# A change to a kernel

A Trainium2 kernel in raw Bass. Each change is traced through the code before it is run; then its result is given, and at the end why.

## The inputs

From the reference program:

~~~python
D_MODEL = 1024
BATCH = 1
SEQ = 256
DEPTH = 2
DEC_BATCH = 8
DEC_SEQ = 1
PAST_LEN = 2048
PAGE_SIZE = 128
MIX_WIDTH = D_MODEL
HG_WIDTH = 3 * D_MODEL // 8
HG_DK = 64
HG_DV = 64
HG_HEADS = HG_WIDTH // HG_DV
RET_WIDTH = 3 * D_MODEL // 8
RET_DV = 64
RET_HEADS = RET_WIDTH // RET_DV
RET_DK = RET_DV // 2
RET_QK = RET_HEADS * RET_DK
S5_WIDTH = MIX_WIDTH - HG_WIDTH - RET_WIDTH
S5_GROUP = 16
S5_GROUPS = S5_WIDTH // S5_GROUP
S5_STATE = 64
D_FF = 4 * D_MODEL
IN_WIDTH = 4 * HG_WIDTH + 2 * RET_QK + 2 * RET_WIDTH + S5_WIDTH
CHUNK = 16
ROPE_BASE = 10000.0
EPS = 1e-5
ALPHA = (2.0 * DEPTH) ** 0.25
BETA = (8.0 * DEPTH) ** -0.25
kernel_name = "hymba_hgrn2_retnet_s5_deepnorm_step"
~~~

The reference program's inputs, by name, type and shape:

~~~text
x_prompt: float32 [1, 256, 1024]
x_sample: float32 [8, 1, 1024]
state_hgrn: float32 [2, 8, 6, 64, 64]
state_ret: float32 [2, 8, 6, 32, 64]
state_s5_re: float32 [2, 8, 16, 64]
state_s5_im: float32 [2, 8, 16, 64]
w_in: float32 [2, 1024, 2944]
hgrn_lb_logits: float32 [2, 384]
hgrn_norm_w: float32 [2, 64]
ret_norm_w: float32 [2, 384]
s5_log_dt: float32 [2, 16]
s5_a_re: float32 [2, 16, 64]
s5_a_im: float32 [2, 16, 64]
s5_b_re: float32 [2, 16, 64, 16]
s5_b_im: float32 [2, 16, 64, 16]
s5_c_re: float32 [2, 16, 16, 64]
s5_c_im: float32 [2, 16, 16, 64]
s5_d: float32 [2, 256]
s5_glu_w: float32 [2, 256, 256]
s5_glu_b: float32 [2, 256]
w_out: float32 [2, 1024, 1024]
ln1_w: float32 [2, 1024]
ln1_b: float32 [2, 1024]
w_up: float32 [2, 1024, 4096]
w_down: float32 [2, 4096, 1024]
ln2_w: float32 [2, 1024]
ln2_b: float32 [2, 1024]
~~~

## The kernel

This version passes the check below. Parts that the changes do not touch are left out, as marked.

~~~python
from contextlib import ExitStack
import numpy as np
import concourse.bass as bass
from concourse import mybir
ALU = mybir.AluOpType
ACT = mybir.ActivationFunctionType
F32 = mybir.dt.float32
F32R = mybir.dt.float32r
U8 = mybir.dt.uint8
DEPTH = 2
D_MODEL = 1024
SEQ = 256
NSAMP = 8
PAST_LEN = 2048
T = SEQ + NSAMP
# ... lines 16 to 18 left out
HG_FT = HEADS * DV // 128
RET_DK = 32
S5_TILES = 8
# ... lines 22 to 28 left out
GELU_C0 = 2.0 * (2.0 / np.pi) ** 0.5
GELU_C1 = GELU_C0 * 0.044715
# ... lines 31 to 53 left out
PV = {}
# ... lines 55 to 62 left out
for _name, _n in (("ident", 128), ("head_mean", 128), ("model_mean", 128), ("cos", T), ("sin", T),
                  ("decay", HEADS * 256), ("k_decay", 512), ("gamma", 2), ("eps", 1), ("pair_sum", 2), ("quad_sum", 4), ("steps", S5_CHUNKS)):
# ... lines 65 to 67 left out
MATS = 512 + 512 + 512 + 512
PLAN = [{c: [] for c in range(N_CHUNKS)} for _ in range(DEPTH)]
def _plan(step, *names, layers=range(DEPTH)):
    for layer in layers:
        PLAN[layer][step] += names
# ... lines 73 to 79 stand in the diff
for _l in range(DEPTH):
# ... lines 81 to 97 stand in the diff
    _plan(17, ("ret_score", 2), ("ret_score", 3), layers=(_l,))
    _plan(18, ("tr_rv_sample",), ("tr_rk_sample",), ("tr_rv", 0), ("tr_rv", 1), ("ret_score", 4), ("ret_score", 5), layers=(_l,))
    _plan(17 + _s, ("hg_o_sample",), ("hg_o", 0), ("hg_o", 1), ("hg_o", 2), ("hg_state",), layers=(_l,))
    _plan(19 + _s, ("hg_ms", 0), ("hg_ms", 1), ("hg_ms", 2), layers=(_l,))
_plan(20, ("ret_kv", 0), ("ret_kv", 1), ("ret_o", 0), ("ret_o", 1), ("ret_o", 2), ("ret_state",))
_plan(21, ("ret_o_sample",))
_plan(22, ("ret_mu", 0), ("ret_mu", 1), ("ret_mu", 2))
_plan(23, ("ret_var", 0), ("ret_var", 1), ("ret_var", 2))
for _k in range(KT - 2):
    _plan(OUT0 + _k + 2, ("ln_mu_part", 0, _k))
    _plan(DOWN_B + 2 * _k + 3, ("ln_mu_part", 1, _k))
_plan(UP_A - 1, ("ln1_mu",), ("ln1_var",))
for _l in range(DEPTH - 1):
    _plan(TABLES_AT, *[("s5_tab_in", _l + 1, _t) for _t in range(4)], layers=(_l,))
    _plan(TABLES_AT + 1, *[("s5_tab_near", _l + 1, _h) for _h in range(2)], layers=(_l,))
_plan(N_CHUNKS - 1, ("ln2_mu",), ("ln2_var",))
UNIT_ORDER = [(_l, u) for _l in range(DEPTH) for c in range(N_CHUNKS) for u in PLAN[_l][c] if u[0] not in ("s5_out", "ln_mu_part")]
UNIT_AT = {u: n for n, u in enumerate(UNIT_ORDER)}
# ... lines 116 to 118 left out
def build(nc, xT, weights, vectors, matrices, constants, level_masks, state_hg, state_rt, state_s5,
          y_out, hg_p_out, rt_p_out, s5_p_out, hg_s_out, rt_s_out, s5_s_out):
    with ExitStack() as ctx:
        def sb(name, shape, dt=F32):
            return ctx.enter_context(nc.sbuf_tensor(name, shape, dt))
        def sem(name):
            return ctx.enter_context(nc.semaphore(name))
# ... lines 126 to 132 left out
        MIX = sb("MIX", [128, KT, T])
# ... lines 134 to 140 left out
        s5x0 = sb("s5x0", [128, DEPTH, 2, S5_TILES, NSAMP])
        Cs = sb("Cs", [128, S5_TILES, 32])
        s5xs = sb("s5xs", [128, 2, S5_TILES, NSAMP])
        s5fin = sb("s5fin", [128, 2, S5_TILES])
        par = sb("par", [128, 20, S5_TILES])
# ... lines 146 to 149 left out
        near = sb("near", [128, 2, HG_FT, 2, 128])
        V_tok = sb("V_tok", [128, 2, 2, 384])
        with ExitStack() as mixers:
            def msb(name, shape, dt=F32):
                return mixers.enter_context(nc.sbuf_tensor(name, shape, dt))
            scratch = msb("scratch", [128, 8448])
            Kg = msb("Kg", [128, HG_FT, T])
            Qg = msb("Qg", [128, HG_FT, T])
# ... lines 158 to 164 stand in the diff
        with ExitStack() as mlp:
            def fsb(name, shape, dt=F32):
                return mlp.enter_context(nc.sbuf_tensor(name, shape, dt))
            h_high = fsb("h_high", [128, FF_HALF, T], F32R)
            h_low = fsb("h_low", [128, FF_HALF, T], F32R)
            relu = fsb("relu", [128, 2, T])
            h_full = fsb("h_full", [128, 2, T])
        def flat(a, b):
            return scratch[:, a:b]
        tab_in = late[:, 0:2048].rearrange("p (j r n) -> p j r n", j=S5_TILES, r=2)
        tab_out = late[:, 2048:4608].rearrange("p (r j d c) -> p r j d c", r=2, j=S5_TILES, d=S5_STEP + 1)
        gates = late[:, 0:1584].rearrange("p (a b) -> p a b", a=6)
        v_own = late[0:NSAMP, 1584:2608].rearrange("p (a b) -> p a b", a=NSAMP)
        vs_tok = late[0:NSAMP, 4608:5376].rearrange("p (a b) -> p a b", a=2)
        ks_tok = late[0:NSAMP, 5376:6016]
# ... lines 180 to 185 stand in the diff
        qs_rt = flat(2048, 3072).rearrange("p (a b v) -> p a b v", a=2, b=NSAMP)
        qdec = [flat(3072 + 1536 * i, 3840 + 1536 * i).rearrange("p (a b) -> p a b", a=3) for i in range(2)]
        kdec = [flat(3840 + 1536 * i, 4608 + 1536 * i).rearrange("p (a b) -> p a b", a=3) for i in range(2)]
        level_space = flat(3072, 6144)
        qs_hg = flat(1536, 3072).rearrange("p (a b v) -> p a b v", a=3, b=NSAMP)
        RS = flat(6144, 8448).rearrange("p (a b) -> p a b", a=HEADS)
        head_sq = flat(4608, 4608 + 6 * T).rearrange("p (a b) -> p a b", a=6)
        swapped = X1[:, 0:2, :]
        sig_f, sig_n, gel = X1[:, 0:3, :], X1[:, 3:6, :], X1[:, 6:8, :]
        Gg = X1[:, 3:6, :].rearrange("p a b -> p (a b)")[:, 0:3 * SEQ].rearrange("p (a b) -> p a b", a=3)
        Vf, Y = MIX[:, 0:6, :], MIX[:, 6:8, :]
        sq0 = flat(KT * T, KT * T + T)
        sq_r = flat(KT * T + T, KT * T + 2 * T)
        sq = flat(0, KT * T).rearrange("p (a b) -> p a b", a=KT)
        def cv(name):
            a, n = CV[name]
            return consts[:, a:a + n]
# ... lines 203 to 208 left out
        B_s5 = mats[:, 0:512].rearrange("p (s r n) -> p s r n", s=2, r=2)
# ... lines 210 to 227 left out
        gate_ready = sem("gate_ready")
        chunk_done = sem("chunk_done")
        tile_free = [sem(f"tile_free{i}") for i in range(STREAM_BANKS)]
        unit_done = sem("unit_done")
# ... lines 232 to 234 left out
        u_ready = sem("u_ready")
# ... lines 236 to 253 left out
        gel_ready = sem("gel_ready")
# ... lines 255 to 258 left out
        relu_ready = sem("relu_ready")
        hhigh_ready = sem("hhigh_ready")
        ahigh_ready = sem("ahigh_ready")
        stp_ready = sem("stp_ready")
# ... lines 263 to 268 stand in the diff
        pow_ready = sem("pow_ready")
        tab_ready = sem("tab_ready")
        ustep_ready = sem("ustep_ready")
        s5end_ready = sem("s5end_ready")
# ... lines 273 to 275 left out
        near_ready = sem("near_ready")
# ... lines 277 to 282 left out
        gelarg_ready = sem("gelarg_ready")
# ... lines 284 to 295 left out
        s5fin_ready = sem("s5fin_ready")
        cleared = sem("cleared")
# ... lines 298 to 329 left out
        def _(pool):
# ... lines 331 to 333 left out
            def own_block(l, i):
# ... lines 335 to 343 left out
                src = vs_tok[:, i // 3, 128 * (i % 3):128 * (i % 3) + 128]
# ... lines 345 to 349 left out
            pool.memset(s5_near[:, :, :], 0.0).then_inc(cleared, 1)
            pool.memset(near[:, :, :, :, :], 0.0).then_inc(cleared, 1)
            pool.memset(st_p[:, :, :], 0.0).then_inc(cleared, 1)
            pool.memset(level_space, 0.0).then_inc(cleared, 1)
# ... lines 354 to 358 left out
            pool.dma_start(s5x0[:, :, :, :, :], state_s5).then_inc(const_loaded, 16)
            for l in range(DEPTH):
# ... lines 361 to 363 left out
                else:
                    pool.wait_ge(chunk_done, l * N_CHUNKS)
                    pool.memset(level_space, 0.0).then_inc(cleared, 1)
                for k in range(N_IN):
# ... lines 368 to 372 left out
                    if k == 18 + s:
                        pool.wait_ge(shg_ready, 3 * l + 3)
                        pool.dma_start(hg_s_out[l], S_hg[:, :, :, :]).then_inc(outs["hg_s"], 16)
                        pool.wait_ge(s5fin_ready, 2 * l + 2)
                        pool.dma_start(s5_p_out[l], s5fin[:, :, :]).then_inc(outs["s5_p"], 16)
                        pool.dma_start(s5_s_out[l], s5xs[:, :, :, :]).then_inc(outs["s5_s"], 16)
# ... lines 379 to 388 left out
                if l + 1 < DEPTH:
                    pool.wait_ge(unit_done, unit_index(l, ("glu", 1)) + 1)
# ... lines 391 to 400 left out
        def _(pe):
            def unit(l, name):
                g = unit_index(l, name)
                need(pe, unit_free[g % MIX_BANKS], g // MIX_BANKS)
                return mix_bank[g % MIX_BANKS]
            fences = [0]
            def row_tile_fence(mm):
                fences[0] += 1
                mm.then_inc(row_tile_done, 1)
                pe.wait_ge(row_tile_done, fences[0])
# ... lines 411 to 431 left out
            def s5_sel(l, u):
                pe.wait_ge(u_ready, 2 * l + 2)
                b = unit(l, u)
                for q in range(4):
                    for i in range(S5_STEP):
                        mm = pe.matmul(b[32 * i:32 * i + 32, 128 * q:128 * q + 128].rearrange("p (s k) -> p s k", s=2), ident[:, 32 * q:32 * q + 32],
                                       U[:, :, i:SEQ:S5_STEP], start=True, stop=True, tile_position=(0, 32 * i))
                mm.then_inc(unit_done, 1)
            def s5_in(l, u):
# ... lines 441 to 444 left out
                b = unit(l, u)
                for jj in range(4):
                    for r in range(2):
                        at = 256 * r + 64 * jj
                        mm = pe.matmul(b[:, at:at + 64], tab_in[:, 4 * h + jj, r, :], U_step[:, jj, h, :], start=True, stop=True)
# ... lines 450 to 463 stand in the diff
                pe.wait_ge(s5end_ready, 2 * l + 2)
                for s in range(2):
                    for t in range(S5_STEP):
                        for q in range(4):
                            o = y5_bank[32 * q:32 * q + 32, s, 64 * t:64 * t + 64]
                            pe.matmul(o, s5_near[:, 4 * s + q, 32 * t:32 * t + 32], U_step[:, q, s, :], start=True, stop=False, tile_position=(0, 32 * q))
                        for r in range(2):
                            for q in range(4):
                                o = y5_bank[32 * q:32 * q + 32, s, 64 * t + 1:64 * t + 64]
                                mm = pe.matmul(o, tab_out[:, r, 4 * s + q, t + 1, :], s5_end[:, r, 4 * s + q, 0:63], start=False, stop=(r == 1),
                                               tile_position=(0, 32 * q))
                mm.then_inc(y5_done, 1)
            def s5_out_sample(l, u):
                pe.wait_ge(xss_ready, l + 1)
                b = unit(l, u)
                for j in range(8):
                    q = 32 * (j % 4)
                    o = b[q:q + 32, 8 * (j // 4):8 * (j // 4) + 8]
                    pe.matmul(o, C_s5[:, j, 0, :], s5xs[:, 0, j, :], start=True, stop=False, tile_position=(0, q))
# ... lines 483 to 502 left out
            def tr_hk_sample(l, u):
                pe.wait_ge(gate_ready, 9 * l + 9)
                transposes(l, u, Kg, NSAMP, sample)
# ... lines 506 to 508 left out
                pe.wait_ge(ret_ready, 2 * l + 1)
                transposes(l, u, KR, 128, token_tile(u[1]))
            def tr_hkd(l, u):
                pe.wait_ge(dec_ready, 9 * l + 9)
                transposes(l, u, kdec[0], 128, token_tile(u[1]))
# ... lines 514 to 519 stand in the diff
                for c, (h, f, t) in enumerate(NEAR_PARTS[part]):
                    if c == 2 and part == 2:
                        row_tile_fence(mm)
                    rows = slice(64 * h, 64 * h + 64)
                    pos = (64 * h, 0)
                    o = b[:, 128 * c:128 * c + 128]
                    if r == 0:
                        ov = o.rearrange("p (n c) -> p n c", c=2)
                        qv = Qg[rows, f, token_tile(t)].rearrange("p (n c) -> p n c", c=2)
                        pe.matmul(ov[:, :, 0], Kg[rows, f, token_tile(t)], qv[:, :, 0], start=True, stop=True, tile_position=pos)
                        mm = pe.matmul(ov[:, :, 1], kdec[0][rows, f, token_tile(t)], qv[:, :, 1], start=True, stop=True, tile_position=pos)
                    else:
                        mm = pe.matmul(o, kdec[r % 2][rows, f, token_tile(t)], qdec[r % 2][rows, f, token_tile(t)], start=True, stop=True, tile_position=pos)
                mm.then_inc(unit_done, 1)
            def hg_far(l, u):
                pe.wait_ge(dec_ready, 9 * l + 8)
                b = unit(l, u)
# ... lines 537 to 541 left out
            def hg_state(l, u):
                pe.wait_ge(kt_ready, 2 * l + 2)
                b = unit(l, u)
                for h in range(HEADS):
                    o = b[64 * (h % 2):64 * (h % 2) + 64, 64 * (h // 2):64 * (h // 2) + 64]
                    for t in range(2):
                        mm = pe.matmul(o, kt_hg[:, t, 64 * h:64 * h + 64], V_tok[:, t, 0, 64 * h:64 * h + 64], start=(t == 0), stop=(t == 1),
                                       tile_position=(0, 64 * (h % 2)))
                mm.then_inc(unit_done, 1)
            def hg_kv(l, u):
# ... lines 552 to 555 left out
                for h in range(2):
                    mm = pe.matmul(b[64 * h:64 * h + 64, :].rearrange("p (b v) -> p b v", b=8), ks_tok[:, 128 * ft + 64 * h:128 * ft + 64 * h + 64],
                                   v_own[:, :, 64 * h:64 * h + 64], start=True, stop=True, tile_position=(0, 64 * h))
                mm.then_inc(unit_done, 1)
            def ret_kv(l, u):
                i = u[1]
                pe.wait_ge(ks_ready, 2 * l + 2)
                b = unit(l, u)
                for h in range(4 * i, min(4 * i + 4, HEADS)):
                    pe.wait_ge(vown_ready, 6 * l + 3 + h // 2 + 1)
                    o = b[32 * (h % 4):32 * (h % 4) + 32, :].rearrange("p (b v) -> p b v", b=8)
                    mm = pe.matmul(o, ks_tok[:, 384 + 32 * h:384 + 32 * h + 32], v_own[:, :, 64 * (h % 2):64 * (h % 2) + 64],
                                   start=True, stop=True, tile_position=(0, 32 * (h % 4)))
# ... lines 569 to 571 left out
                        mm.then_inc(vown_read, 1)
                        pe.wait_ge(vown_read, 2 * l + 2)
                        pe.sem_inc(unit_done, 1)
                    if h == 5:
                        mm.then_inc(unit_done, 1)
# ... lines 577 to 583 stand in the diff
                for h in range(2):
                    o = b[64 * h:64 * h + 64, :]
                    hc = slice(128 * ft + 64 * h, 128 * ft + 64 * h + 64)
                    pos = (0, 64 * h)
                    pe.matmul(o[:, 0:128], V_tok[:, 0, 0, hc], near[:, h, ft, 0, :], start=True, stop=True, tile_position=pos)
                    pe.matmul(o[:, 128:256], V_tok[:, 0, 0, hc], far[:, h, ft, :], start=True, stop=False, tile_position=pos)
                    mm = pe.matmul(o[:, 128:256], V_tok[:, 1, 0, hc], near[:, h, ft, 1, :], start=False, stop=True, tile_position=pos)
                mm.then_inc(unit_done, 1)
            def hg_o_sample(l, u):
                pe.wait_ge(qshg_ready, l + 1)
                b = unit(l, u)
                for ft in range(3):
                    for bp in range(NSAMP // 2):
                        at = 2 * (4 * ft + bp)
                        mm = pe.matmul(b[:, at:at + 2], qs_hg[:, ft, 2 * bp:2 * bp + 2, :].rearrange("p b v -> p (b v)"), cv("pair_sum"), start=True, stop=True)
                mm.then_inc(unit_done, 1)
            def ret_o_sample(l, u):
                pe.wait_ge(qsrt_ready, l + 1)
                b = unit(l, u)
# ... lines 603 to 607 left out
            def ret_score(l, u):
# ... lines 609 to 613 left out
                pe.matmul(b[:, 256:384], KR[q:q + 32, i, 128:256], QR[q:q + 32, i, 128:256], start=True, stop=True, tile_position=(q, 0)).then_inc(unit_done, 1)
# ... lines 615 to 638 left out
            def glu(l, u):
# ... lines 640 to 644 left out
            def head_mean(l, u, src):
                b = unit(l, u)
                pe.matmul(b[:, 0:T], cv("head_mean"), src, start=True, stop=True).then_inc(unit_done, 1)
# ... lines 648 to 676 left out
            units = dict(s5_tab_in=s5_tab_in, s5_tab_near=s5_tab_near, s5_sel=s5_sel, s5_in=s5_in, s5_in_sample=s5_in_sample, s5_out=s5_out, s5_out_sample=s5_out_sample, tr_hi=tr_hi, tr_hi_sample=tr_hi_sample,
                         tr_rv=tr_rv, tr_rv_sample=tr_rv_sample, tr_hk_sample=tr_hk_sample, tr_rk_sample=tr_rk_sample, tr_rk=tr_rk, tr_hkd=tr_hkd,
                         hg_level=hg_level, hg_far=hg_far, hg_state=hg_state, hg_kv=hg_kv, ret_kv=ret_kv, hg_o=hg_o, hg_o_sample=hg_o_sample,
# ... lines 680 to 714 left out
        def _(act):
            def tile(l, c):
                return dense_tile(act, l, c)
            def got(l, name):
                act.wait_ge(unit_done, unit_index(l, name) + 1)
                return bank(l, name), unit_freed(l, name)
            def copied(s, n, freed):
                act.wait_ge(s, n)
                act.sem_inc(freed, 1)
            def split_high(n):
# ... lines 725 to 729 left out
                act.activation(w_high[:, n % SPLIT_SLOTS, :], w_raw[:, n % RAW_SLOTS, :], ACT.Copy).then_inc(high_ready, 1)
# ... lines 731 to 735 left out
            def s5_rot(l):
                act.wait_ge(turn_ready, l + 1)
                act.activation(rot[:, :, :, :], turns[l][:, 0:1024].rearrange("p (r j k) -> p r j k", r=2, j=S5_TILES), ACT.Sin).then_inc(rot_ready, 1)
            def table_copies(l, lx, part):
                if part == 0:
                    for t in range(4):
                        b, fu = got(l, ("s5_tab_in", lx, t))
                        act.activation(tab_in[:, 2 * t:2 * t + 2, :, :], b[:, :].rearrange("p (j r n) -> p j r n", j=2, r=2), ACT.Copy).then_inc(tab_ready, 1)
                        copied(tab_ready, 12 * lx + t + 1, fu)
                else:
                    for h in range(2):
                        b, fu = got(l, ("s5_tab_near", lx, h))
                        bv = b[:, :].rearrange("p (j n) -> p j n", j=4)
                        for i in range(S5_STEP):
# ... lines 750 to 755 stand in the diff
            def mixer_work(l, c):
                if HF < c <= HF + 3:
                    i = c - 1 - HF
                    lb, one_lb = low[:, l, i:i + 1], low[:, 6 + l, i:i + 1]
                    p, fr = tile(l, HF + i)
                    act.activation(sig_f[:, i, :], p, ACT.Sigmoid).then_inc(sig_ready, 1)
                    act.activation(sig_n[:, i, :], p, ACT.Sigmoid, scale=-1.0).then_inc(sig_ready, 1)
                    copied(sig_ready, 6 * l + 2 * i + 2, fr)
                    act.wait_ge(bounds_ready, 1)
                    act.activation(Fg[:, i, :], sig_f[:, i, 0:SEQ], ACT.Identity, scale=one_lb, bias=lb).then_inc(gate_ready, 1)
                    act.activation(Fs[:, i, :], sig_f[:, i, SEQ:T], ACT.Identity, scale=one_lb, bias=lb).then_inc(gate_ready, 1)
                    act.activation(Kg[:, i, :], sig_n[:, i, :], ACT.Copy, scale=one_lb).then_inc(gate_ready, 1)
                elif HQ < c <= HQ + 3:
                    i = c - 1 - HQ
                    p, fr = tile(l, HQ + i)
                    act.activation(Qg[:, i, :], p, ACT.Sigmoid).then_inc(qsig_ready, 1)
                elif SU < c <= SU + 2:
                    i = c - 1 - SU
                    p, fr = tile(l, SU + i)
                    act.activation(U[:, i, :], p, ACT.Copy).then_inc(u_ready, 1)
                    copied(u_ready, 2 * l + i + 1, fr)
                elif HI < c <= HI + 3:
                    i = c - 1 - HI
                    p, fr = tile(l, HI + i)
                    act.activation(Vf[:, i, :], p, ACT.Copy).then_inc(v_ready, 1)
                    copied(v_ready, 6 * l + i + 1, fr)
                elif RQ < c <= RQ + 4:
                    i = c - 1 - RQ
                    p, fr = tile(l, RQ + i)
                    dst = QR[:, i, :] if i < 2 else KR[:, i - 2, :]
                    act.activation(dst, p, ACT.Copy, scale=1.0 if i < 2 else RET_DK ** -0.5).then_inc(rqk_ready, 1)
                    copied(rqk_ready, 4 * l + i + 1, fr)
                elif RV < c <= RV + 3:
                    i = c - 1 - RV
                    p, fr = tile(l, RV + i)
                    act.activation(Vf[:, 3 + i, :], p, ACT.Copy).then_inc(v_ready, 1)
                    copied(v_ready, 6 * l + 3 + i + 1, fr)
# ... lines 793 to 798 stand in the diff
                    act.wait_ge(cleared, 1)
                    table_copies(0, 0, 1)
                if c == S5_FROM[l] + 1:
                    b, fu = got(l, ("s5_sel",))
                    act.activation(U_step, b[:, :].rearrange("p (q s k) -> p q s k", q=4, s=2), ACT.Copy).then_inc(ustep_ready, 1)
                    copied(ustep_ready, l + 1, fu)
                if c == 12:
                    act.wait_ge(table_ready, l + 1)
                    for t in range(2):
                        b, fu = got(l, ("tr_hi", t))
                        act.activation(V_tok[:, t, 0, :], b[:, 0:384], ACT.Copy).then_inc(vtok_ready, 1)
                        copied(vtok_ready, 4 * l + t + 1, fu)
                    b, fu = got(l, ("tr_hi_sample",))
                    act.activation(vs_tok[:, 0, :], b[0:NSAMP, 0:384], ACT.Copy).then_inc(vs_ready, 1)
                    copied(vs_ready, 2 * l + 1, fu)
# ... lines 814 to 823 stand in the diff
                        copied(gel_ready, 3 * l + m + 2, fu)
                if c == 16 + s:
                    for h in range(2):
                        b, fu = got(l, ("hg_far", h))
                        act.activation(far[:, h, :, :], b[:, 0:384].rearrange("p (a b) -> p a b", a=3), ACT.Copy).then_inc(far_ready, 1)
                        copied(far_ready, 2 * l + h + 1, fu)
                if c == 17 + s:
                    for t in range(2):
                        b, fu = got(l, ("tr_hkd", t))
                        act.activation(kt_hg[:, t, :], b[:, 0:384], ACT.Copy).then_inc(kt_ready, 1)
                        copied(kt_ready, 2 * l + t + 1, fu)
                if c == 18 + s:
                    b, fu = got(l, ("hg_o_sample",))
                    pv_ = b[:, 0:24].rearrange("p (f b h) -> p f b h", f=3, b=4)
                    for h in range(2):
                        for bb in range(2):
                            dst = MIX[64 * h:64 * h + 64, 0:3, SEQ:T].rearrange("p f (b c) -> p f b c", c=2)[:, :, :, bb]
                            act.activation(dst, pv_[64 * bb:64 * bb + 64, :, :, h], ACT.Copy).then_inc(ohg_copied, 1)
                    copied(ohg_copied, 7 * l + 4, fu)
                    for ft in range(3):
                        b, fu = got(l, ("hg_o", ft))
                        act.activation(MIX[:, ft, 0:SEQ], b[:, 0:SEQ], ACT.Copy).then_inc(ohg_copied, 1)
# ... lines 846 to 851 left out
                    act.activation(st_p[:, 0:3, :], b[:, 0:192].rearrange("p (a b) -> p a b", a=3), ACT.Copy).then_inc(stp_ready, 1)
                    copied(stp_ready, 3 * l + 1, fu)
                if c == 19:
                    b, fu = got(l, ("tr_rv_sample",))
                    act.activation(vs_tok[:, 1, :], b[0:NSAMP, 0:384], ACT.Copy).then_inc(vs_ready, 1)
                    copied(vs_ready, 2 * l + 2, fu)
                    b, fu = got(l, ("tr_rk_sample",))
                    act.activation(ks_tok[:, 384:640], b[0:NSAMP, 0:256], ACT.Copy).then_inc(ks_ready, 1)
                    copied(ks_ready, 2 * l + 2, fu)
                    for t in range(2):
                        b, fu = got(l, ("tr_rv", t))
                        act.activation(V_tok[:, t, 1, :], b[:, 0:384], ACT.Copy).then_inc(vtok_ready, 1)
                        copied(vtok_ready, 4 * l + 2 + t + 1, fu)
                if c == 20 + s:
                    for ft in range(3):
                        b, fu = got(l, ("hg_ms", ft))
                        act.activation(head_sq[:, ft, :], b[:, 0:T], ACT.Sqrt, bias=cv("eps")).then_inc(hsd_ready, 1)
                        copied(hsd_ready, 3 * l + ft + 1, fu)
                if c == 21:
                    for ft in range(3):
                        b, fu = got(l, ("ret_o", ft))
                        act.activation(MIX[:, 3 + ft, 0:SEQ], b[:, 0:SEQ], ACT.Copy).then_inc(ort_copied, 1)
                        copied(ort_copied, 11 * l + ft + 1, fu)
                    b, fu = got(l, ("ret_state",))
                    act.activation(st_p[:, 3, :], b[:, 0:64], ACT.Copy).then_inc(stp_ready, 1)
                    act.activation(st_p[0:64, 4, :], b[0:64, 64:128], ACT.Copy).then_inc(stp_ready, 1)
                    copied(stp_ready, 3 * l + 3, fu)
                if c == 22:
                    b, fu = got(l, ("ret_o_sample",))
                    pq = b[:, 0:32].rearrange("p (i b h) -> p i b h", i=2, b=4)
                    for hp in range(2):
                        for bb in range(2):
                            dst = MIX[64 * hp:64 * hp + 64, 3:6, SEQ:T].rearrange("p f (b c) -> p f b c", c=2)[:, :, :, bb]
                            src = pq[64 * bb:64 * bb + 64, :, :, :]
                            act.activation(dst[:, 0:2, :], src[:, 0, :, hp::2].rearrange("p b h -> p h b"), ACT.Copy).then_inc(ort_copied, 1)
                            act.activation(dst[:, 2, :], src[:, 1, :, hp], ACT.Copy).then_inc(ort_copied, 1)
# ... lines 888 to 892 left out
            def split_a(l, m, ready, n):
                act.wait_ge(ready, n)
                act.activation(a_high[:, m, :], MIX[:, m, :], ACT.Copy).then_inc(ahigh_ready, 1)
            def mixer_end(l):
# ... lines 897 to 902 left out
                for ft in range(3):
                    b, fu = got(l, ("ret_var", ft))
                    act.activation(head_sq[:, 3 + ft, :], b[:, 0:T], ACT.Sqrt, bias=cv("eps")).then_inc(rsd_ready, 1)
# ... lines 906 to 908 left out
            def norm(l, w):
# ... lines 910 to 914 left out
                act.activation(sq[:, 0, :], b[:, 0:T], ACT.Sqrt, bias=cv("eps")).then_inc(lnsd_ready, 1)
                copied(lnsd_ready, 2 * l + w + 1, fu)
                for m in range(KT):
# ... lines 918 to 921 left out
                    if not (w and l == DEPTH - 1):
                        act.wait_ge(ln_ready, n)
                        act.activation(a_high[:, m, :], x[:, m, :], ACT.Copy).then_inc(ahigh_ready, 1)
            def hidden(l, m):
# ... lines 926 to 933 left out
                act.activation(h_high[:, m % FF_HALF, :], h_full[:, m % 2, :], ACT.Copy).then_inc(hhigh_ready, 1)
# ... lines 935 to 942 left out
            for m in range(KT):
                if m % 2 == 0:
                    act.wait_ge(x_loaded[m // 2], 16)
                act.activation(a_high[:, m, :], X[:, m, :], ACT.Copy).then_inc(ahigh_ready, 1)
# ... lines 947 to 973 left out
        def _(dve):
            last = {"sem": None, "n": 0}
            count = {}
            def put(ins, s=None):
                s = dve_step if s is None else s
                count[s.name] = count.get(s.name, 0) + 1
                ins.then_inc(s, 1)
                last["sem"], last["n"] = s, count[s.name]
            def settle():
                dve.wait_ge(last["sem"], last["n"])
            def chain(ins, s=None):
                put(ins, s)
                settle()
# ... lines 987 to 989 left out
            def got(l, name):
                dve.wait_ge(unit_done, unit_index(l, name) + 1)
                return bank(l, name), unit_freed(l, name)
            def tile(l, c):
                return dense_tile(dve, l, c)
            tt, ts, stt, cp = dve.tensor_tensor, dve.tensor_scalar, dve.scalar_tensor_tensor, dve.tensor_copy
            DT, RC, RS_, COS, SIN, TH, ZR, EX, MAG, ABR, ABI, DEN, GR, GI, T0, T1, T2, PC, PS, NR = range(20)
            def row(i):
                return par[:, i, :]
            def split_low(n):
                if n >= DEPTH * N_CHUNKS:
                    return
                dve.wait_ge(high_ready, n + 1)
                put(tt(w_low[:, n % SPLIT_SLOTS, :], w_raw[:, n % RAW_SLOTS, :], w_high[:, n % SPLIT_SLOTS, :].bitcast(F32), ALU.subtract), low_ready)
            def split_a(l, part, k, src, m):
                dve.wait_ge(ahigh_ready, 24 * l + 8 * part + k + 1)
                put(tt(a_low[:, m, :], src[:, m, :], a_high[:, m, :].bitcast(F32), ALU.subtract), a_ready)
            def s5_tables(l):
# ... lines 1008 to 1080 left out
                def wide(i, shape):
                    return row(i).unsqueeze(1).unsqueeze(3).broadcast_to(shape)
# ... lines 1083 to 1087 left out
                for i in range(S5_STEP - 1, 0, -1):
                    src, dst = s5_pow_in[l][:, :, :, i, :], s5_pow_in[l][:, :, :, i - 1, :]
# ... lines 1090 to 1106 left out
                for d in range(S5_STEP):
                    src, dst = tab_out[:, :, :, d, :], tab_out[:, :, :, d + 1, :]
# ... lines 1109 to 1119 left out
            def s5_half(l, h):
# ... lines 1121 to 1123 left out
                shape = [128, 2, 4, S5_CHUNKS]
                c = rot[:, 0, js, :].unsqueeze(1).broadcast_to(shape)
                s = rot[:, 1, js, :].unsqueeze(1).broadcast_to(shape)
# ... lines 1127 to 1131 left out
                put(tt(P1[:, 0:256], P1[:, 0:256], P2[:, 256:512], ALU.add))
                chain(tt(P1[:, 256:512], P1[:, 256:512], P2[:, 0:256], ALU.subtract))
                for r in range(2):
                    at = slice(256 * r, 256 * r + 256)
                    put(dve.tensor_tensor_scan(P2[:, at], mag_step[:, js, :].rearrange("p j k -> p (j k)"), P1[:, at], 0.0, ALU.mult, ALU.add))
                settle()
                put(tt(p1, p2, c, ALU.mult))
                chain(tt(p3, p2, s, ALU.mult))
                put(tt(s5_end[:, 0, js, :], p1[:, 0, :, :], p3[:, 1, :, :], ALU.subtract))
                put(tt(s5_end[:, 1, js, :], p1[:, 1, :, :], p3[:, 0, :, :], ALU.add), s5end_ready)
            def hgrn_q(l, j):
                dve.wait_ge(qsig_ready, 3 * l + j + 1)
# ... lines 1144 to 1149 stand in the diff
                    dve.wait_ge(outs["s5_p"], 16 * l)
                    dve.wait_ge(outs["s5_s"], 16 * l)
                last_re, last_im = (s5_end[:, r, :, S5_CHUNKS - 1:S5_CHUNKS].rearrange("p j k -> p (j k)") for r in range(2))
                put(tt(s5fin[:, 0, :], last_re, row(GR), ALU.mult))
                chain(tt(row(T0), last_im, row(GI), ALU.mult))
                put(tt(s5fin[:, 0, :], s5fin[:, 0, :], row(T0), ALU.subtract))
                put(tt(s5fin[:, 1, :], last_re, row(GI), ALU.mult))
                chain(tt(row(T1), last_im, row(GR), ALU.mult))
                put(tt(s5fin[:, 1, :], s5fin[:, 1, :], row(T1), ALU.add), s5fin_ready)
# ... lines 1159 to 1174 stand in the diff
                dve.wait_ge(y5_done, l + 1)
                for m in range(2):
                    by_step = dict(t=S5_STEP)
                    put(stt(Y[:, m, 0:256].rearrange("p (k t) -> p k t", **by_step), U[:, m, 0:256].rearrange("p (k t) -> p k t", **by_step),
                            pv(l, "d")[:, m:m + 1], y5_bank[:, m, :].rearrange("p (t k) -> p k t", **by_step), ALU.mult, ALU.add))
                free(y5_free)
                b, fu = got(l, ("s5_out_sample",))
                for m in range(2):
# ... lines 1183 to 1190 stand in the diff
            def level_decay(l, r):
                half = 1 << r
                k_l, k_r = halves(Kg[:, :, 0:256], half)
                q_l, q_r = halves(Qg[:, :, 0:256], half)
                F_l, F_r = halves(Fg[:, :, :], half)
                G_l, G_r = halves(Gg[:, :, :], half)
                if r >= 2:
                    dve.wait_ge(unit_done, unit_index(l, ("hg_level", r - 2, 2)) + 1)
                if r == 0:
# ... lines 1200 to 1209 stand in the diff
                put(tt(halves(kdec[r % 2], half)[0], k_l, G_l, ALU.mult), dec_ready)
                nb = 3 * SEQ // (2 * half)
                F2 = Fg[:, :, :].rearrange("p f (n c) -> p (f n) c", c=2 * half)
                G2 = Gg[:, :, :].rearrange("p f (n c) -> p (f n) c", c=2 * half)
                settle()
                chain(tt(G2[:, :, 0:half], G2[:, :, 0:half], F2[:, :, 2 * half - 1:2 * half].broadcast_to([128, nb, half]), ALU.mult))
                if r < 7:
                    put(tt(F2[:, :, half:2 * half], F2[:, :, half:2 * half], F2[:, :, half - 1:half].broadcast_to([128, nb, half]), ALU.mult))
            def near_level(l, r):
                for part in range(3):
                    b, fu = got(l, ("hg_level", r, part))
                    m = masks[:, r, :].unsqueeze(1).unsqueeze(1).broadcast_to([128, 2, 2, 128])
                    dst = near[:, part, 0:2, :, :] if part < 2 else near[:, :, 2, :, :]
                    put(dve.copy_predicated(dst, m, b[:, :].rearrange("p (a c t) -> p a c t", a=2, c=2)))
                    if part == 1:
                        free(got(l, ("hg_level", r, 0))[1])
                        dve.sem_inc(fu, 1)
                free(fu)
                dve.sem_inc(near_ready, 1)
# ... lines 1229 to 1256 left out
            def ret_sample_add(l, i):
# ... lines 1258 to 1260 left out
                put(stt(S, S, cv("gamma")[0:n, i:i + 1], b[0:n, :], ALU.mult, ALU.add), srt_ready)
                free(fu)
            def ret_sample_q(l):
                settle()
                for i in range(2):
                    put(tt(qs_rt[:, i, :, :], S_rt[:, i, :, :], QR[:, i, SEQ:T].unsqueeze(2).broadcast_to([128, NSAMP, DV]), ALU.mult),
                        qsrt_ready if i == 1 else None)
            def ret_scores(l, h):
                b, fu = got(l, ("ret_score", h))
# ... lines 1270 to 1272 left out
            def ret_k_decay(l, t):
                b, fu = got(l, ("tr_rk", t))
                put(tt(kt_rt[:, t, :], b[:, 0:256], k_decay[:, t, :], ALU.mult), ktr_ready)
                free(fu)
            def mixer_work(l, c):
                if c in (S5_FROM[l] + 2, S5_FROM[l] + 3):
                    s5_half(l, c - S5_FROM[l] - 2)
# ... lines 1280 to 1300 stand in the diff
                    dve.wait_ge(unit_done, unit_index(l, ("hg_level", 6, 2)) + 1)
                    settle()
                    put(tt(kdec[0], Kg[:, :, 0:256], Gg, ALU.mult), dec_ready)
                    if l:
                        hgrn_sample_add(l, 2)
                if c == 15:
                    dve.wait_ge(rqk_ready, 4 * l + 4)
                    rotary(l, KR)
# ... lines 1309 to 1315 stand in the diff
                    for t in range(2):
                        ret_k_decay(l, t)
                if 17 <= c < 20:
                    for h in range(2):
# ... lines 1320 to 1331 left out
                if c == 23:
                    for ft in range(3):
                        b, fu = got(l, ("ret_mu", ft))
# ... lines 1335 to 1391 left out
            chain(tt(low[:, 4, :], lg[0], lg[1], ALU.max))
            chain(tt(low[:, 2, :], lg[0], low[:, 4, :], ALU.subtract))
            chain(tt(low[:, 3, :], lg[1], low[:, 4, :], ALU.subtract))
            first_table = s5_tables(0)
# ... lines 1396 to 1407 stand in the diff
            chain(tt(low[:, 2, :], low[:, 0, :], low[:, 4, :], ALU.mult))
            chain(tt(low[:, 3, :], low[:, 1, :], low[:, 4, :], ALU.mult))
            chain(tt(low[:, 0, :], low[:, 2, :], low[:, 2, :], ALU.subtract))
            chain(tt(low[:, 3, :], low[:, 2, :], low[:, 3, :], ALU.add))
            chain(tt(low[:, 1, :], low[:, 3, :], low[:, 2, :], ALU.subtract))
            for l in range(DEPTH):
                chain(ts(low[:, 6 + l, :], low[:, l, :], -1.0, 1.0, ALU.mult, ALU.add), bounds_ready if l == DEPTH - 1 else None)
            for l in range(DEPTH):
                for c in range(N_CHUNKS):
                    split_low(l * N_CHUNKS + c + AHEAD)
                    if l == 0 and c < TABLE_STEPS:
                        pieces(PIECES[c])
# ... lines 1420 to 1478 left out
    def put(name, value):
        a, n = CV[name]
        c[:, a:a + n] = value
# ... lines 1482 to 1513 left out
def kernel(**inputs):
# ... lines 1515 to 1523 left out
    def put(name, value):
        at, n = PV[name]
        vec[:, :, at:at + n] = value
# ... lines 1527 to 1577 left out
~~~

## The check

Each version is built for the chip and then run in the instruction-level simulator with its race detector on. The run must end, and the outputs must be finite and agree with the reference within bounds. A version can fail by a data race, a semaphore race, a deadlock, NaN or inf, wrong values, a read of memory that it has not written, or a refusal by the build. The simulator fills memory that was never written with NaN and refuses most reads of bytes that still belong to an earlier tile.

## Change 1, to the kernel above

~~~diff
--- before.py
+++ after.py
@@ -73,7 +73,7 @@
 S5_FROM = (11, 2)
 LATER = (2, 0)
 TABLES_AT = UP_B + 11
-PIECES = (3, 4, 2, 2, 2, 2, 2, 2, 2)
+PIECES = (2, 3, 3, 2, 2, 2, 2, 2, 2)
 TABLE_STEPS = len(PIECES)
 _plan(10, *[("s5_tab_in", 0, _t) for _t in range(4)], layers=(0,))
 _plan(11, *[("s5_tab_near", 0, _h) for _h in range(2)], layers=(0,))
@@ -81,17 +81,17 @@
     _plan(S5_FROM[_l], ("s5_sel",), layers=(_l,))
     _plan(S5_FROM[_l] + 1, ("s5_in", 0), layers=(_l,))
     _plan(S5_FROM[_l] + 2, ("s5_in", 1), layers=(_l,))
-    _plan((14, 10)[_l], ("s5_in_sample",), layers=(_l,))
+    _plan((14, 5)[_l], ("s5_in_sample",), layers=(_l,))
 for _l in range(DEPTH):
     _s = LATER[_l]
     for _r in range(7):
         _plan(8 + _s + _r, *[("hg_level", _r, part) for part in range(3)], layers=(_l,))
     _plan(11, ("tr_hi", 0), ("tr_hi", 1), ("tr_hi_sample",), ("tr_hk_sample",), layers=(_l,))
-    _plan((15, 8)[_l], ("s5_out",), layers=(_l,))
-    _plan((15, 12)[_l], ("s5_out_sample",), layers=(_l,))
+    _plan((15, 6)[_l], ("s5_out",), layers=(_l,))
+    _plan((15, 7)[_l], ("s5_out_sample",), layers=(_l,))
     for _f in range(3):
         _plan(13 + _s + _f, ("hg_kv", _f), layers=(_l,))
-    _plan((18, 15)[_l], ("glu", 0), ("glu", 1), layers=(_l,))
+    _plan((18, 10)[_l], ("glu", 0), ("glu", 1), layers=(_l,))
     _plan(15 + _s, ("hg_far", 0), ("hg_far", 1), layers=(_l,))
     _plan(16, ("tr_rk", 0), ("tr_rk", 1), ("ret_score", 0), ("ret_score", 1), layers=(_l,))
     _plan(16 + _s, ("tr_hkd", 0), ("tr_hkd", 1), layers=(_l,))
@@ -158,7 +158,6 @@
             Fg = msb("Fg", [128, HG_FT, SEQ])
             Fs = msb("Fs", [128, HG_FT, NSAMP])
             U = msb("U", [128, 2, T])
-            s5tmp = msb("s5tmp", [128, 2, S5_TILES, NSAMP])
             QR = msb("QR", [128, 2, T])
             KR = msb("KR", [128, 2, T])
             late = msb("late", [128, 6016])
@@ -180,6 +179,8 @@
         P1, P2, P3 = flat(0, 512), flat(512, 1024), flat(1024, 1536)
         U_step = flat(1536, 2048).rearrange("p (q s k) -> p q s k", q=4, s=2)
         s5_end = flat(2048, 3072).rearrange("p (r j k) -> p r j k", r=2, j=S5_TILES)
+        s5tmp = flat(0, 256).rearrange("p (i r j t) -> p i r j t", i=2, r=2, j=S5_TILES)
+        U_wide = flat(8192, 8256).rearrange("p (h q t) -> p h q t", h=2, q=4)
         kt_hg = flat(0, 768).rearrange("p (a b) -> p a b", a=2)
         far = flat(768, 1536).rearrange("p (a b c) -> p a b c", a=2, b=3)
         kt_rt = flat(3072, 3584).rearrange("p (a b) -> p a b", a=2)
@@ -263,6 +264,9 @@
         dve_step = sem("dve_step")
         par_ready = sem("par_ready")
         table_ready = sem("table_ready")
+        uwide_ready = sem("uwide_ready")
+        near_top_ready = sem("near_top_ready")
+        first_ready = sem("first_ready")
         turn_ready = sem("turn_ready")
         rot_ready = sem("rot_ready")
         steps_loaded = sem("steps_loaded")
@@ -450,14 +454,12 @@
                 mm.then_inc(unit_done, 1)
             def s5_in_sample(l, u):
                 pe.wait_ge(mats_loaded, 16 * (l + 1))
-                b = unit(l, u)
-                bv = b[:, 0:128].rearrange("p (r j t) -> p r j t", r=2, j=8)
-                for q in range(0, 128, 32):
-                    for s in range(2):
-                        for r in range(2):
-                            mm = pe.matmul(bv[:, r, 4 * s + q // 32, :], B_s5[q:q + 32, s, r, :], U[q:q + 32, s, 256:T], start=True, stop=True, tile_position=(q, 0))
-                    if q < 96:
-                        row_tile_fence(mm)
+                pe.wait_ge(uwide_ready, l + 1)
+                b = unit(l, u)
+                for r in range(2):
+                    for h in range(2):
+                        at = 64 * r + 32 * h
+                        mm = pe.matmul(b[:, at:at + 32], B_s5[:, h, r, :], U_wide[:, h, :, :].rearrange("p q t -> p (q t)"), start=True, stop=True)
                 mm.then_inc(unit_done, 1)
             def s5_out(l, u):
                 need(pe, y5_free, l)
@@ -514,6 +516,7 @@
             def hg_level(l, u):
                 r, part = u[1:]
                 if r == 0:
+                    pe.wait_ge(first_ready, 2 * l + 1)
                     pe.wait_ge(q_ready, l + 1)
                 pe.wait_ge(dec_ready, 9 * l + r + 1)
                 b = unit(l, u)
@@ -577,7 +580,8 @@
             def hg_o(l, u):
                 ft = u[1]
                 if ft == 0:
-                    pe.wait_ge(near_ready, 7 * l + 7)
+                    pe.wait_ge(near_ready, 5 * l + 5)
+                    pe.wait_ge(near_top_ready, 9 * l + 9)
                     pe.wait_ge(far_ready, 2 * l + 2)
                     pe.wait_ge(vtok_ready, 4 * l + 2)
                 b = unit(l, u)
@@ -750,6 +754,17 @@
                             rows = slice(32 * i, 32 * i + 32)
                             act.activation(s5_near[rows, 4 * h:4 * h + 4, 32 * i:128], bv[rows, :, 32 * i:128], ACT.Copy).then_inc(tab_ready, 1)
                         copied(tab_ready, 12 * lx + 4 * h + 8, fu)
+            def near_top(l, r):
+                blocks = [(0, 64)] if r == 6 else [(0, 32), (64, 32)]
+                act.wait_ge(near_ready, 5 * l + 5)
+                for part in range(3):
+                    b, fu = got(l, ("hg_level", r, part))
+                    bv = b[:, :].rearrange("p (a c t) -> p a c t", a=2, c=2)
+                    dst = near[:, part, 0:2, :, :] if part < 2 else near[:, :, 2, :, :]
+                    for at, n in blocks:
+                        act.activation(dst[at:at + n, :, :, at + n:at + 2 * n], bv[at:at + n, :, :, at + n:at + 2 * n], ACT.Copy).then_inc(near_top_ready, 1)
+                    done = 2 * (part + 1) if r == 5 else 6 + part + 1
+                    copied(near_top_ready, 9 * l + done, fu)
             def gate_sigmoid(l, i):
                 p, _ = tile(l, HGT + i)
                 act.activation(gates[:, i, :], p, ACT.Sigmoid).then_inc(gsig_ready, 1)
@@ -793,6 +808,17 @@
                 elif HGT < c <= HGT + 5:
                     gate_sigmoid(l, c - 1 - HGT)
                 s = LATER[l]
+                if c == 7 + s:
+                    act.wait_ge(gate_ready, 9 * l + 9)
+                    act.wait_ge(cleared, 4 + l)
+                    k2 = Kg[:, :, 0:256].rearrange("p f (n c) -> p f n c", c=2)
+                    f2 = Fg[:, :, :].rearrange("p f (n c) -> p f n c", c=2)
+                    g2 = Gg[:, :, :].rearrange("p f (n c) -> p f n c", c=2)
+                    d2 = kdec[0].rearrange("p f (n c) -> p f n c", c=2)
+                    act.activation(d2[:, :, :, 1], k2[:, :, :, 1], ACT.Copy).then_inc(first_ready, 1)
+                    act.activation(g2[:, :, :, 0], f2[:, :, :, 1], ACT.Copy).then_inc(first_ready, 1)
+                if c in (14 + s, 15 + s):
+                    near_top(l, c - 9 - s)
                 if l == 0 and c == 11:
                     table_copies(0, 0, 0)
                 if l == 0 and c == 12:
@@ -814,10 +840,10 @@
                     b, fu = got(l, ("tr_hk_sample",))
                     act.activation(ks_tok[:, 0:384], b[0:NSAMP, 0:384], ACT.Copy).then_inc(ks_ready, 1)
                     copied(ks_ready, 2 * l + 1, fu)
-                if c == (17, 14)[l]:
+                if c == (17, 9)[l]:
                     act.wait_ge(gelarg_ready, l + 1)
-                    act.activation(gel, gel, ACT.Sigmoid).then_inc(gel_ready, 1)
-                if c == (19, 16)[l]:
+                    act.activation(gel, gel, ACT.Sigmoid, scale=GELU_C1).then_inc(gel_ready, 1)
+                if c == (19, 11)[l]:
                     for m in range(2):
                         b, fu = got(l, ("glu", m))
                         act.activation(gel[:, m, :], b[:, 0:T], ACT.Sigmoid, bias=pv(l, "glu_b")[:, m:m + 1]).then_inc(gel_ready, 1)
@@ -1144,6 +1170,10 @@
                 p, fr = tile(l, HQ + j)
                 put(tt(Qg[:, j, :], Qg[:, j, :], p, ALU.mult), None if j < 2 else q_ready)
                 free(fr)
+            def s5_sample_inputs(l):
+                dve.wait_ge(u_ready, 2 * l + 2)
+                shape = [128, 2, 4, NSAMP]
+                put(tt(U_wide[:, :, :, :], U[:, :, SEQ:T].unsqueeze(2).broadcast_to(shape), cv("quad_sum").unsqueeze(1).unsqueeze(3).broadcast_to(shape), ALU.mult), uwide_ready)
             def s5_states(l):
                 settle()
                 if l:
@@ -1159,16 +1189,17 @@
                 b, fu = got(l, ("s5_in_sample",))
                 bv = b[:, 0:128].rearrange("p (r j t) -> p r j t", r=2, j=8)
                 def wide(i):
-                    return row(i).unsqueeze(2).broadcast_to([128, 8, NSAMP])
-                for cr, ci, src in ((ABR, ABI, s5x0[:, l, :, :, :]), (GR, GI, bv)):
-                    for r, op in enumerate((ALU.subtract, ALU.add)):
-                        put(tt(s5tmp[:, 0, :, :], src[:, r, :, :], wide(cr), ALU.mult))
-                        chain(tt(s5tmp[:, 1, :, :], src[:, 1 - r, :, :], wide(ci), ALU.mult))
-                        if cr == ABR:
-                            chain(tt(s5xs[:, r, :, :], s5tmp[:, 0, :, :], s5tmp[:, 1, :, :], op))
-                        else:
-                            chain(tt(s5tmp[:, 0, :, :], s5tmp[:, 0, :, :], s5tmp[:, 1, :, :], op))
-                            chain(tt(s5xs[:, r, :, :], s5xs[:, r, :, :], s5tmp[:, 0, :, :], ALU.add), s5fin_ready if r == 1 else None)
+                    return row(i).unsqueeze(1).unsqueeze(3).broadcast_to([128, 2, S5_TILES, NSAMP])
+                by_re, by_im = s5tmp[:, 0, :, :, :], s5tmp[:, 1, :, :, :]
+                put(tt(by_re, s5x0[:, l, :, :, :], wide(ABR), ALU.mult))
+                chain(tt(by_im, s5x0[:, l, :, :, :], wide(ABI), ALU.mult))
+                put(tt(s5xs[:, 0, :, :], by_re[:, 0, :, :], by_im[:, 1, :, :], ALU.subtract))
+                chain(tt(s5xs[:, 1, :, :], by_re[:, 1, :, :], by_im[:, 0, :, :], ALU.add))
+                put(tt(by_re, bv, wide(GR), ALU.mult))
+                chain(tt(by_im, bv, wide(GI), ALU.mult))
+                put(tt(by_re[:, 0, :, :], by_re[:, 0, :, :], by_im[:, 1, :, :], ALU.subtract))
+                chain(tt(by_re[:, 1, :, :], by_re[:, 1, :, :], by_im[:, 0, :, :], ALU.add))
+                chain(tt(s5xs[:, :, :, :], s5xs[:, :, :, :], by_re, ALU.add), s5fin_ready)
                 dve.sem_inc(fu, 1)
                 dve.sem_inc(xss_ready, 1)
             def s5_gelu_argument(l):
@@ -1183,8 +1214,7 @@
                     put(stt(Y[:, m, 256:T], U[:, m, 256:T], pv(l, "d")[:, m:m + 1], b[:, 8 * m:8 * m + 8], ALU.mult, ALU.add))
                 free(fu)
                 chain(tt(gel, Y, Y, ALU.mult))
-                chain(ts(gel, gel, GELU_C1, GELU_C0, ALU.mult, ALU.add))
-                put(tt(gel, gel, Y, ALU.mult), gelarg_ready)
+                put(stt(gel, gel, GELU_C0 / GELU_C1, Y, ALU.add, ALU.mult), gelarg_ready)
             def halves(x, half):
                 v = x.rearrange("p f (n c) -> p f n c", c=2 * half)
                 return v[:, :, :, 0:half], v[:, :, :, half:2 * half]
@@ -1200,10 +1230,9 @@
                     dve.wait_ge(gate_ready, 9 * l + 9)
                 settle()
                 if r == 0:
-                    put(cp(halves(kdec[0], 1)[1], k_r))
                     put(tt(halves(kdec[0], 1)[0], k_l, F_r, ALU.mult), dec_ready)
                     put(dve.memset(G_r, 1.0))
-                    put(cp(G_l, F_r))
+                    dve.wait_ge(first_ready, 2 * l + 2)
                     chain(tt(F_r, F_r, F_l, ALU.mult))
                     return
                 put(tt(halves(qdec[r % 2], half)[1], q_r, F_r, ALU.mult))
@@ -1280,21 +1309,23 @@
                 s = LATER[l]
                 if 6 <= c < 9:
                     hgrn_q(l, c - 6)
-                if c == (15, 11)[l]:
+                if c == (15, 6)[l]:
                     s5_states(l)
-                if c == (16, 13)[l]:
+                if c == (16, 8)[l]:
                     s5_gelu_argument(l)
-                if 9 + s <= c < 16 + s:
+                if 9 + s <= c < 14 + s:
                     near_level(l, c - 9 - s)
                 if 14 + s <= c < (19, 16)[l]:
                     hgrn_sample_add(l, c - 14 - s)
+                if c == (12, 4)[l]:
+                    s5_sample_inputs(l)
                 if c == 7 + s:
                     dve.wait_ge(cleared, 4 + l)
                 if 7 + s <= c < 15 + s:
                     level_decay(l, c - 7 - s)
                 if c == 12:
                     hgrn_sample_decay(l)
-                if c == (17, 14)[l]:
+                if c == (17, 9)[l]:
                     dve.wait_ge(gel_ready, 3 * l + 1)
                     put(tt(Y, Y, gel, ALU.mult), gelu_done)
                 if c == 15 + s:
@@ -1309,7 +1340,7 @@
                     rotary(l, QR)
                 if c == 16 + s:
                     hgrn_sample_q(l)
-                if c == (19, 16)[l]:
+                if c == (19, 11)[l]:
                     dve.wait_ge(gel_ready, 3 * l + 3)
                     put(tt(Y, Y, gel, ALU.mult), glu_done)
                 if c == 17:
@@ -1396,12 +1427,12 @@
             def pieces(n):
                 for _ in range(n):
                     next(first_table, None)
-            pieces(3)
-            for n in range(1):
-                split_low(n)
+            pieces(1)
+            split_low(0)
             for m in range(KT):
                 split_a(0, 0, m, X, m)
             split_low(1)
+            pieces(1)
             dve.wait_ge(softmax_exp, 1)
             chain(tt(low[:, 4, :], low[:, 0, :], low[:, 1, :], ALU.add))
             chain(dve.reciprocal(low[:, 4, :], low[:, 4, :]))
~~~

### Trace

1. Inventory, in diff order.
 - `PIECES` becomes (2, 3, 3, 2, 2, 2, 2, 2, 2).
 - Layer 1 plan: `s5_in_sample` at 5, `s5_out` at 6, `s5_out_sample` at 7, `glu` at 10.
 - `s5tmp` moves to scratch words 0:256 with five dims. New `U_wide` is at 8192:8256.
 - New semaphores: `uwide_ready`, `near_top_ready`, `first_ready`.
 - PE: `s5_in_sample` becomes four K=128 matmuls. `hg_level` and `hg_o` waits change.
 - ACT: `near_top` takes levels 5 and 6. Two level-0 copies are added at c = 7+s. The gelu sigmoid gains a scale and moves.
 - DVE: `s5_sample_inputs`, fused `s5_states` arithmetic, a shorter gelu argument, five near levels, new step numbers, and a reordered prelude.

2. `U_wide` values. `U[:, :, SEQ:T].unsqueeze(2)` is [128,2,1,8], and `quad_sum` unsqueezed is [128,1,4,1]. Both broadcast to [128,2,4,8]. If `quad_sum[p,q]` marks p//32 == q, as its name and width suggest (its fill is left out), the product keeps one quadrant per q. The matmul writes columns 64r + 32h + 8q + t. The reader `bv` has r stride 64, j stride 8, j = 4h+q: last trip r=1, h=1 is 96:128, j=7 at 120:128. Agreed. Operands are SBUF, output PSUM, 32 columns.

3. Can separate `start=True` groups harm one another? Column ranges are disjoint and nothing accumulates later. The Trainium skill's PSUM page says `first_mm` clears bits and not data, so all four results survive. All four use full rows, so removing the fences leaves no row-tile pair in the bank. `fences` counts its own calls and stays in step.

4. Who else owns 8192:8256? `RS` covers 6144:8448. In layer 0 `U_wide` is written at c=12 and read by PE at step 14; DVE waits on that unit at c=15 before its score steps from 17. In layer 1 the region also falls in the MLP low buffer. The write at c=4 waits `u_ready` 4, whose ACT copies need PE tiles of layer 1, after the MLP matmuls. Could the layer 0 table inputs sit here? DVE at c=12 runs `near_level(0, 1)` first, which waits for a unit of step 11, planned after both table units. `rot` and `mag_step` have left-out addresses and cannot be tested.

5. `s5tmp` over `P1`. `s5_half` runs at c = 13, 14 and `s5_states` at 15, on DVE, with `settle()` first. In layer 1 these are 4, 5 and 6. The next owner is `kt_hg` (0:768), written by ACT at c = 17+s after `tr_hkd`. PE issues that after `dec_ready` 9l+9, incremented by DVE at c = 15+s, later than the chained `s5_states`. Ordered in both layers.

6. `s5_states` arithmetic: real = by_re[0] − by_im[1], imaginary = by_re[1] + by_im[0], as in the removed loop. Reuse of `by_re` follows a settled chain. `s5fin_ready` gets one in the first part and one at the end, two per layer, matching Pool's 2l+2. Only `bv` is in PSUM, one input per instruction. Layer 1 writes at c=6 still wait for both output DMAs.

7. Gelu: (Y² + C0/C1)·Y scaled by C1 equals C1·Y³ + C0·Y. The square is chained before the stt reads it, so the value is unchanged.

8. Level 0 copies. ACT waits `gate_ready` 9l+9, which covers Fg, Kg and its last read of `sig_n`, and `cleared` 4+l. Pool gives 4 clears in layer 0 and the fifth in layer 1. ACT writes odd `kdec[0]` and even `Gg`; DVE writes even `kdec[0]` and odd `Gg`. Could DVE overwrite odd `Fg` while ACT reads it? `dve.wait_ge(first_ready, 2 * l + 2)` stands before `F_r` is multiplied in place, and also precedes level 1's read of `G_l`. PE waits `first_ready` 2l+1 and `dec_ready` before reading `kdec[0]`.

9. Near levels. Level 5 has half 32: keys 0:32 with queries 32:64, keys 64:96 with queries 96:128. The blocks (0,32), (64,32) select exactly these. Level 6 is (0,64). Increments are 2, 4, 6 then 7, 8, 9; `copied` asks for those, and `hg_o` for 9l+9. `near_ready` now makes five per layer. ACT waits for all five, so DVE's predicated writes are finished provided `free`, whose body is left out, settles first. In layer 1 the ACT write follows units issued after layer 0's `hg_o`.

10. Removed DVE reads of levels 5 and 6: did they guard operands? `level_decay` 7 waits for unit 5 itself, and the final `kdec[0]` write waits explicitly for `hg_level` 6. Those guards remain.

11. Circular waits in layer 1. `s5_half` ends at c=5, PE `s5_out` is step 6, `s5_states` at c=6 feeds step 7, gelu argument at c=8, sigmoid at c=9, product at DVE c=9, `glu` at step 10, ACT and DVE at c=11. Each wait points backward or to ACT work at the same step. The bank count is left out; with four banks as a trial, `glu` 1 waits on level 2 part 0, freed by `near_level(2)`, which precedes DVE's `gel_ready` wait.

12. Bank release on ACT in layer 0, same trial. Step 15 is L5a, L5b, L5c, sample output, kv0. kv0 needs L5a, freed by ACT at c=16, whose `near_ready` need was met at DVE c=15. Step 16's `tr_rk` 0 needs L6a, freed at ACT c=17 before the gelu wait. No cycle appears.

13. Table pieces. Old total is 3 + 21 = 24; new is 2 + 20 = 22. Would the generator stop short? `next(first_table, None)` tolerates surplus, but the yields are in left-out lines. ACT's table waits in the prelude are likewise unseen. This count stays undecidable and shows no fault by itself.

14. Weighing. Printed waits and counts agree for every moved unit. The riskiest new access is ACT reading odd `Fg` beside DVE's in-place product, closed by `dve.wait_ge(first_ready, 2 * l + 2)`. Remaining doubt lies in the piece count and hidden scratch aliases. The forecast is a pass, with a hang as the leading alternative.

Verdict before the run: it passes the check (chance of passing: 75 in 100).

### Result

The version passed the check. It also gave the right result on a Trainium2 chip.

## Why change 1 passed

A near version failed with a data race:

~~~text
RaceCondition: Single-core race (core 0)
WRITE(near) without proper synchronization with prior op WRITE(near) which is DVE instruction #209, but this WRITE is only synchronized with DVE instructions through #208.
Prior Instruction I-9411 : DVE CopyPredicated wait:S[unit_done]>=27 out=[dt.float32@near_set:[[1536, 128], [1, 512]]] in=[dt.uint8@masks_set+512:[[896, 128], [0, 2], [0, 2], [1, 128]], dt.float32@mix2_set:[[512, 128], [1, 512]]]  update:S[dve_step]++1
[cut]
~~~

From that version to this one:

~~~diff
--- before.py
+++ after.py
@@ -757,4 +757,5 @@
             def near_top(l, r):
                 blocks = [(0, 64)] if r == 6 else [(0, 32), (64, 32)]
+                act.wait_ge(near_ready, 5 * l + 5)
                 for part in range(3):
                     b, fu = got(l, ("hg_level", r, part))
~~~

The place most easily broken is the hand-over of `near` from DVE to ACT. DVE's `near_level` now covers levels 0 to 4 and ACT's `near_top` covers 5 and 6. `act.wait_ge(near_ready, 5 * l + 5)` keeps the two writers ordered, since `near_level` ends with `free(fu)`, which has to settle first, and then `dve.sem_inc(near_ready, 1)`, five times per layer.

The near version lacks exactly that wait. Its message names DVE #209, a `CopyPredicated` with `unit_done>=27` and mask offset 512 = 4 × 128. Counting the layer 0 plan, the 27th unit is `("hg_level", 4, 0)`, so this is level 4, part 0. The later WRITE is likely `near_top`'s first copy for level 5, part 0; the message does not name it.

Without the wait, ACT had only `unit_done`. Level 5's matmuls need `dec_ready` from `level_decay(0, 5)` at c = 14, while `near_level(0, 4)` runs at c = 15. A finished unit of level 5, part 0 therefore need not cover #209. The predicated copy's output pattern spans all 512 words of the part, so it overlaps ACT's blocks for the checker. Whether unordered writes would spoil values on the chip was not run. The rule comes from the message: a second engine's write needs a wait that covers the first's.

The trace in hindsight. Step 9 decided it: it found the two writers, counted five `near_ready` increments per layer and placed the ACT wait behind them. Step 14 ranked the odd `Fg` access as riskiest; the near version shows `near` was at least as exposed, but step 9 had closed it. Resting on left-out lines or a guess: step 2 (`quad_sum` fill), step 4 (`rot`, `mag_step`, the MLP buffer placement), step 9 (`free`), steps 11 and 12 (four banks as a trial) and step 13 (yields of the table generator). The pass settles that no cycle arises with the real bank count and that the checker saw no unordered alias; it does not reveal the hidden bodies.

To carry over. When some writes of a shared buffer move to another engine, check that the new writer waits on the old writer's completion count, because a wait for its own PSUM input need not cover that. Recount that semaphore's total per layer for every waiter.
